# A change to a kernel

A Trainium2 kernel in Tile. Each change is traced through the code before it is run; then its result is given, and at the end why.

## The inputs

From the reference program:

~~~python
D_MODEL = 1024
BATCH = 1
SEQ = 512
DEPTH = 1
DEC_BATCH = 8
DEC_SEQ = 8
PAST_LEN = 4096
PAGE_SIZE = 128
M_HEADS = 4
M_HEAD_DIM = 128
M_WIDTH = M_HEADS * M_HEAD_DIM
M_CONV = 4
M_CHUNK = 64
R_HEADS = 8
R_HEAD_DIM = 64
R_WIDTH = R_HEADS * R_HEAD_DIM
R_DECAY_LORA = 64
R_A_LORA = 64
R_GATE_LORA = 128
R_COLS = 3 * R_WIDTH + R_DECAY_LORA + R_A_LORA + R_GATE_LORA
D_FF = 2816
F_CONV = 3
PLE_DIM = 256
EPS = 1e-6
GN_EPS = 64e-5
M_QK = 0
M_V = 2 * M_WIDTH
M_O = 3 * M_WIDTH
M_I = 4 * M_WIDTH
M_F = M_I + M_HEADS
M_END = M_F + M_HEADS
R_START = M_END
R_END = R_START + R_COLS
G_START = R_END
N_IN = G_START + 2 * D_MODEL
RC_R = 0
RC_K = R_WIDTH
RC_V = 2 * R_WIDTH
RC_W = 3 * R_WIDTH
RC_A = RC_W + R_DECAY_LORA
RC_G = RC_A + R_A_LORA
kernel_name = "mlstm_rwkv7_gated_hybrid_step"
_first_inputs = setup_inputs
_narrow_inputs = setup_inputs
~~~

## The kernel

This version passes the check below. Parts that the changes do not touch are left out, as marked.

~~~python
import math
import numpy as np
import concourse.bass as bass
from concourse import mybir
F32 = mybir.dt.float32
F32R = mybir.dt.float32r
AF = mybir.ActivationFunctionType
ALU = mybir.AluOpType
AX = mybir.AxisListType
PSUM = bass.MemoryType.PSUM
DRAM = bass.MemoryType.DRAM
P = 128
D = 1024
TP = 512
NB = 8
TS = 8
T = TP + NB * TS
HF = T // 2
KD = D // P
NFF = 22
RT = 14
EPS = 1e-6
# ... lines 23 to 29 stand in the diff
                  ("m_conv_w", 32), ("m_conv_b", 8), ("m_norm_g", 4), ("r_mix", 14),
                  ("r_w0", 4), ("r_a0", 4), ("r_kk", 4), ("r_ka", 4), ("r_rk", 4),
                  ("r_ln_g", 4), ("r_ln_b", 4), ("f_conv_w", 66), ("f_conv_b", 22),
                  ("i_bias", 1), ("f_bias", 1)):
    VEC[_name] = _n
    _n += _w
NV = _n
# ... lines 37 to 43 stand in the diff
def constants():
    c = np.zeros((P, NC_), np.float32)
    def put(name, a):
# ... lines 47 to 52 stand in the diff
    strict = (j[:, None] < j[None, :]).astype(np.float32)
    incl = (j[:, None] <= j[None, :]).astype(np.float32)
    same = (j[:, None] // 8 == j[None, :] // 8).astype(np.float32)
    ra = np.concatenate([incl, strict], 1)
    ar = np.concatenate([strict, incl], 1)
    put("mk0", np.concatenate([ra, ra], 0))
    put("mk1", np.concatenate([ar, ar], 0))
    ras = np.concatenate([incl * same, strict * same], 1)
# ... lines 61 to 74 stand in the diff
    st0 = ExitStack()
    def pool(stack, name, bufs=1, space=None, **kw):
# ... lines 77 to 79 left out
    with st0:
        cp = pool(st0, "const")
# ... lines 82 to 88 stand in the diff
        cst = cp.tile([P, NC_], F32, name="cst")
        def vcol(name, k=0, rows=P):
            return vec[0:rows, VEC[name] + k:VEC[name] + k + 1]
        def cc(name, w=P, rows=P, off=0):
            a = CST[name] + off
            return cst[0:rows, a:a + w]
        ident = cc("ident")
        ones = cc("ones")
        def wload(src, nk, m=P, pl=None, tags=("wh", "wl"), bufs=3):
            pl = pl or wp
            wr = wp.tile([P, 4, P], F32, tag="wr", name="wr", bufs=4)
            wh = pl.tile([P, 4, P], F32R, tag=tags[0], name="wh", bufs=bufs)
            wl = pl.tile([P, 4, P], F32R, tag=tags[1], name="wl", bufs=bufs)
            SY.dma_start(wr[:, 0:nk, 0:m], src)
# ... lines 103 to 115 stand in the diff
            if ws is None:
                ws = wpieces(src, n, m)
            if halves:
# ... lines 119 to 133 stand in the diff
        def split(pl, tag, src, bufs=1, scale=None):
            xh = pl.tile([P, T], F32R, tag=tag + "h", name=tag + "h", bufs=bufs)
            xl = pl.tile([P, T], F32R, tag=tag + "l", name=tag + "l", bufs=bufs)
            S.copy(xh, src)
            V.tensor_tensor(xl, src, xh, ALU.subtract)
            return xh, xl
# ... lines 140 to 145 left out
        def to_rows(pl, cols, g, tag, pt="m"):
            bc = pl.tile([P, 5, P], F32, tag=tag, name="bc")
# ... lines 148 to 154 left out
        def rms_half(pl, acc, hf, pt="m"):
# ... lines 156 to 179 left out
        def norm_half(pl, xt, acc, hf, gname, out, pt="m"):
# ... lines 181 to 197 left out
        stX = ExitStack()
# ... lines 199 to 203 left out
        d_y = [dr.tile([P, T], F32, name=f"d_y{m}") for m in range(8)]
# ... lines 205 to 220 left out
        mp = pool(stM, "mlstm", side="right", reuse_waits="tile")
        rp = pool(stR, "rwkv", reuse_waits="tile")
        def zeroed(pl, shape, name, val=0.0, dt=F32):
            t = pl.tile(shape, dt, name=name)
            G.memset(t, val)
            return t
# ... lines 227 to 230 left out
        m0 = mp.tile([4, NB], F32, name="m0")
# ... lines 232 to 235 left out
        omix = dv[:, 0:14]
        V.tensor_scalar(omix, vec[:, VEC["r_mix"]:VEC["r_mix"] + 14], -1.0, 1.0, ALU.mult, ALU.add)
# ... lines 238 to 249 left out
        def r_tile(j, tag, bufs=1):
            pss = dense(I["w_in"][j], xs1, halves=j == 12)
            zr = rp.tile([P, 585], F32, tag="zr", name="zr", bufs=2)
            G.memset(zr[:, 0:1], 0.0)
            zs = smp(zr, 1)
            G.tensor_copy(zs[:, :, 0], sts[:, j, :])
# ... lines 256 to 268 stand in the diff
        xgd = r_tile(13, "xgd")
        S.activation(xgd, xgd, AF.Tanh, scale=0.5)
        V.tensor_scalar(xgd, xgd, 0.5, 0.5, ALU.mult, ALU.add)
# ... lines 272 to 275 left out
        NPP = 1
        scr = [[dr.tile([18, 4160], F32, name=f"scr{i}{a}") for a in "qt"] for i in range(2)]
        zt = rp.tile([P, 585], F32, tag="zr", name="zscr", bufs=2)
        G.memset(zt, 0.0)
        for a in scr:
# ... lines 281 to 303 stand in the diff
                c = slice(hf * HF, (hf + 1) * HF)
                pw, pa = bank("r"), bank("r")
                TE.matmul(pw[:, 0:HF], lw[0:64, :], xwa[0:64, c], start=True, stop=True)
                TE.matmul(pa[:, 0:HF], lw[64:128, :], xwa[64:128, c], start=True, stop=True)
                S.activation(sp[:, c], pw[:, 0:HF], AF.Tanh, bias=hw0[:, p:p + 1], scale=0.5)
                S.activation(tha[:, c], pa[:, 0:HF], AF.Tanh, bias=ha0[:, p:p + 1], scale=0.5)
# ... lines 310 to 316 stand in the diff
            S.activation(Wp[:, :, 1:65], cs[:, 0:TP].rearrange("p (c x) -> p c x", c=8), AF.Exp, scale=sc)
            S.activation(Ws[:, :, 1:9], cs[:, TP:T].rearrange("p (c x) -> p c x", c=8), AF.Exp, scale=sc)
            winv = rp.tile([P, T], F32, tag="t4", name="winv")
            S.activation(winv, cs, AF.Exp, scale=-sc)
            sq = rp.tile([P, T], F32, tag="t2", name="sq")
# ... lines 322 to 326 left out
            for w, c, m in token_blocks():
                TE.matmul(pm[0:m, 2 * w:2 * w + 2], sq[:, c], cc("bones")[:, 0:128:64], start=True, stop=True)
            V.tensor_scalar(kc[:, 0:4, :], pm[:, 0:8].rearrange("p (w g) -> p w g", g=2), 1e-24, None, ALU.max)
# ... lines 330 to 340 stand in the diff
                return W[:, 0:520].rearrange("p (i s x) -> p i s x", i=4, s=2)[:, :, :, o:o + 64], Ws[:, :, o:o + 8]
            def put(t, inner, a, b, bs=None):
                d, ds = slots(t, inner)
                V.tensor_tensor(d, pr(a), b if bs is not None else pr(b), ALU.mult)
                if bs is None:
                    V.tensor_tensor(ds, a[:, TP:T], b[:, TP:T], ALU.mult)
                else:
                    V.tensor_tensor(ds.rearrange("p (b x) -> p b x", b=NB), a[:, TP:T].rearrange("p (b x) -> p b x", b=NB), bs, ALU.mult)
# ... lines 349 to 352 left out
            na = rp.tile([P, T], F32, tag="t2", name="na")
            V.tensor_scalar(na, tha, -0.5, -0.5, ALU.mult, ALU.add)
            V.tensor_tensor(na, na, winv, ALU.mult)
            put(BK, 1, nkk, na)
            k2 = rp.tile([P, T], F32, tag="t1", name="k2")
# ... lines 358 to 371 stand in the diff
                TE.matmul(out, BK[r, c * P:(c + 1) * P], AR[r, c * P:(c + 1) * P], start=True, stop=True)
            for par in range(2):
                pms = [bank("r"), bank("r")]
# ... lines 375 to 377 left out
                Gd = (G0, G1)[par]
                mk = cc(f"mk{par}").unsqueeze(1).to_broadcast([P, 4, P])
                for h in range(2):
                    V.tensor_tensor(Gd[:, h, 0:4, :], pms[h].rearrange("p (i x) -> p i x", i=4), mk, ALU.mult)
            pms = [bank("r"), bank("r")]
# ... lines 383 to 466 stand in the diff
            pmv = pm.rearrange("p (w x) -> p w x", w=4)
            S.copy(UV[0:64, 0:8:2, :], pmv[0:64])
# ... lines 469 to 595 stand in the diff
                S.activation(xf[:, c], pss[hf][32:36, 0:HF], AF.Identity, bias=vcol("f_bias", 0, 4))
            S.activation(t1, xf, AF.Abs)
            S.activation(t1, t1, AF.Exp, scale=-1.0)
# ... lines 599 to 627 left out
            s0 = mp.tile([4, NB], F32, name="s0")
# ... lines 629 to 631 left out
            V.tensor_tensor(s0x, cc("s0sel", 32, 4).rearrange("p (h b) -> p h b", h=4),
                            s0.unsqueeze(1).to_broadcast([4, 4, NB]), ALU.mult)
# ... lines 634 to 642 left out
            S.copy(colt[0:64, 4], pm[0:64, 0:P].rearrange("p (g x) -> p g x", g=4)[:, :, 0:4])
            for r, n0, n1 in ((slice(0, P), 0, 4), (slice(0, 64), 4, 5)):
                V.tensor_scalar(colt[r, n0:n1, 1, :], colt[r, n0:n1, 1, :], 0.5, None, ALU.mult)
# ... lines 646 to 652 stand in the diff
            evac_pad(z, pss, 3)
            G.tensor_copy(o_mconv[:, j, 0:3], z[:, TP:TP + 3])
            G.tensor_copy(o_mconv[:, j, 3:27].rearrange("p (b x) -> p b x", b=NB), zs[:, :, TS:TS + 3])
            y = mp.tile([P, 600], F32, tag="zy", name="zy", bufs=1)
            def w(i):
                return vcol("m_conv_w", 8 * i + j)
# ... lines 659 to 665 stand in the diff
            def sv(t):
                return t[:, TP:600].rearrange("p (b x) -> p b x", b=NB)[:, :, 3:11]
# ... lines 668 to 672 left out
        def mlstm_head(h):
            q = qk_tile(h, "q")
            k = qk_tile(4 + h, "k")
            pss = dense(I["w_in"][RT + 8 + h], xs1)
            v = mp.tile([P, T], F32, tag="zy", name="v", bufs=1)
# ... lines 678 to 690 left out
            og = mp.tile([P, T], F32, tag="og", name="og", bufs=1)
# ... lines 692 to 711 left out
            V.tensor_tensor(Es, pM[0:64, 0:64], cc("msmp", 64, 64), ALU.add)
# ... lines 713 to 715 left out
            QM = mp.tile([P, NB * 72], F32, tag="hn", name="QM")
# ... lines 717 to 733 left out
            hn = mp.tile([P, 5, P], F32, tag="hn", name="hn")
# ... lines 735 to 790 left out
        def gate(i):
            pss = dense(I["w_in"][RT + 16 + 8 * (i % 2) + i // 2], xs1)
            th = mp.tile([P, T], F32, tag="gst", name="gst", bufs=2)
            for hf in range(2):
                S.activation(th[:, hf * HF:(hf + 1) * HF], pss[hf][:, 0:HF], AF.Tanh, scale=0.5)
# ... lines 796 to 805 stand in the diff
            SY.dma_start(y, d_y[k])
            return split(pl, f"y{k % 4}", y)
        def gated(m, ab, xs, out):
            pss = dense(I["w_br"][m, :, 4 * ab:4 * ab + 4, :], xs)
            th = gp.tile([P, T], F32, tag="th", name="th", bufs=3)
# ... lines 811 to 825 left out
        for m in range(8):
# ... lines 827 to 829 left out
            xh = bp.tile([P, T], F32R, name=f"mgh{m}")
            xl = bp.tile([P, T], F32R, name=f"mgl{m}")
            S.activation(xh, yb, AF.Copy, scale=0.5)
# ... lines 833 to 839 stand in the diff
        for m in range(8):
# ... lines 841 to 867 left out
        for hf in range(2):
# ... lines 869 to 910 left out
        for hf in range(2):
# ... lines 912 to 921 left out
        for hf in range(2):
# ... lines 923 to 941 left out
def pack(i):
# ... lines 943 to 968 left out
    for n, c in VEC.items():
        if n in ("i_bias", "f_bias"):
            vec[0:4, c] = a["m_" + n][0]
        else:
            t = a[n].reshape(-1, P).T
# ... lines 974 to 979 stand in the diff
    o["st_m"] = np.ascontiguousarray(a["state_mlstm_m"][0].T)
# ... lines 981 to 983 left out
    S = a["state_rwkv_S"][0].reshape(NB, 4, 2, 64, 64)
# ... lines 985 to 1007 left out
def kernel(**inputs):
# ... lines 1009 to 1011 left out
    arrays = pack(inputs)
# ... lines 1013 to 1019 stand in the diff
~~~

## The check

Each version is built for the chip and then run in the instruction-level simulator with its race detector on. The run must end, and the outputs must be finite and agree with the reference within bounds. A version can fail by a data race, a semaphore race, a deadlock, NaN or inf, wrong values, a read of memory that it has not written, or a refusal by the build. The simulator fills memory that was never written with NaN and refuses most reads of bytes that still belong to an earlier tile. Tile gives a tile its slot at its first write; tiles of one tag take their slots in the order in which the code first writes them, while other ready work may be reordered; a deadlock over slots is found when the kernel is built.

## Change 1, to the kernel above

~~~diff
--- before.py
+++ after.py
@@ -23,7 +23,7 @@
 GN_EPS = 64e-5
 KSC = 128.0 ** -0.5
 DEC = math.exp(-0.5)
-PLAN = "r0 m0 g0 g1 r1 m1 g2 g3 r2 m2 g4 g5 r3 m3 g6 g7 g8 g9 g10 g11 g12 g13 g14 g15".split()
+PLAN = "x0 a0 b0 x1 a1 s0 c0 m0 b1 g0 g1 x2 a2 s1 c1 m1 b2 g2 g3 x3 a3 s2 c2 m2 b3 g4 g5 s3 c3 m3 g6 g7 g8 g9 g10 g11 g12 g13 g14 g15".split()
 VEC = {}
 _n = 0
 for _name, _w in (("norm1_g", 8), ("norm2_g", 8), ("ple_norm_g", 8), ("final_norm_g", 8),
@@ -37,7 +37,7 @@
 CST = {}
 _n = 0
 for _name, _w in (("ident", 128), ("ones", 128), ("bones", 128), ("mk0", 128), ("mk1", 128),
-                  ("mk2", 128), ("bmask", 8), ("msmp", 64), ("sel", 512), ("s0sel", 32)):
+                  ("mk2", 128), ("bmask", 8), ("msmp", 64), ("s0sel", 32), ("ident2", 64)):
     CST[_name] = _n
     _n += _w
 NC_ = _n
@@ -47,6 +47,7 @@
         c[:a.shape[0], CST[name]:CST[name] + a.shape[1]] = a
     put("ident", np.eye(P))
     put("ones", np.ones((P, P)))
+    put("ident2", np.concatenate([np.eye(64), np.eye(64)], 0))
     i = np.arange(P)
     put("bones", (i[:, None] // 64 == i[None, :] // 64).astype(np.float32))
     j = np.arange(64)
@@ -61,14 +62,16 @@
     put("mk2", np.concatenate([ras, ras], 0))
     put("bmask", ((i[:, None] % 64) // 8 == np.arange(8)[None, :]).astype(np.float32))
     put("msmp", (1.0 - incl * same) * np.float32(1e30))
-    sel = np.zeros((36, 4, P), np.float32)
     s0s = np.zeros((4, 4, 8), np.float32)
     for h in range(4):
-        sel[h, h] = sel[32 + h, h] = 1.0
         s0s[h, h] = 1.0
-    put("sel", sel.reshape(36, 512))
     put("s0sel", s0s.reshape(4, 32))
     return c
+def selectors():
+    sel = np.zeros((36, 4, P), np.float32)
+    for h in range(4):
+        sel[h, h] = sel[32 + h, h] = 1.0
+    return sel.reshape(36, 512)
 def build(tc, nc, I, O):
     from contextlib import ExitStack
     V, S, G, TE, SY = nc.vector, nc.scalar, nc.gpsimd, nc.tensor, nc.sync
@@ -82,7 +85,7 @@
         wp = pool(st0, "wts")
         ps = pool(st0, "ps", space=PSUM)
         dr = pool(st0, "dram", space=DRAM)
-        nbufs = {"d": 4, "r": 2, "m": 2}
+        nbufs = {"d": 3, "r": 2, "s": 1, "m": 2}
         def bank(tag="m", name="pm"):
             return ps.tile([P, 512], F32, tag=tag, name=name, bufs=nbufs[tag])
         vec = cp.tile([P, NV], F32, name="vec")
@@ -103,13 +106,6 @@
             S.copy(wh[:, 0:nk, 0:m], wr[:, 0:nk, 0:m])
             V.tensor_tensor(wl[:, 0:nk, 0:m], wr[:, 0:nk, 0:m], wh[:, 0:nk, 0:m], ALU.subtract)
             return wh, wl
-        def mm3(pss, wh, wl, j, m, xh, xl, start, stop):
-            for hf in range(2):
-                TE.matmul(pss[hf][0:m, 0:HF], wh[:, j, 0:m], xh[:, hf * HF:(hf + 1) * HF], start=start, stop=False)
-            for hf in range(2):
-                TE.matmul(pss[hf][0:m, 0:HF], wh[:, j, 0:m], xl[:, hf * HF:(hf + 1) * HF], start=False, stop=False)
-            for hf in range(2):
-                TE.matmul(pss[hf][0:m, 0:HF], wl[:, j, 0:m], xh[:, hf * HF:(hf + 1) * HF], start=False, stop=stop)
         def dense(src, xs, m=P, tag="d", halves=False, ws=None):
             pss = [bank(tag, "pd") for _ in range(2)]
             n = len(xs)
@@ -119,15 +115,16 @@
                 for hf in range(2):
                     dense_half(pss[hf], ws, xs, hf, m)
             else:
-                for k in range(n):
-                    mm3(pss, ws[k // 4][0], ws[k // 4][1], k % 4, m, xs[k][0], xs[k][1], k == 0, k == n - 1)
+                for k0 in range(0, n, 4):
+                    for hf in range(2):
+                        dense_half(pss[hf], ws, xs, hf, m, range(k0, min(n, k0 + 4)))
             return pss
         def wpieces(src, n, m=P, pl=None, tags=("wh", "wl"), bufs=3):
             return [wload(src[:, k0:min(n, k0 + 4), :], min(4, n - k0), m, pl, tags, bufs) for k0 in range(0, n, 4)]
-        def dense_half(pm, ws, xs, hf, m=P):
+        def dense_half(pm, ws, xs, hf, m=P, ks=None):
             c = slice(hf * HF, (hf + 1) * HF)
             n = len(xs)
-            for k in range(n):
+            for k in ks or range(n):
                 wh, wl = ws[k // 4]
                 for i, (w, x) in enumerate(((wh, xs[k][0]), (wh, xs[k][1]), (wl, xs[k][0]))):
                     TE.matmul(pm[0:m, 0:HF], w[:, k % 4, 0:m], x[:, c], start=k == 0 and i == 0, stop=k == n - 1 and i == 2)
@@ -256,13 +253,12 @@
             evac_pad(zr, pss, 1)
             G.tensor_copy(o_shift[:, j, 0:1], zr[:, TP:TP + 1])
             G.tensor_copy(o_shift[:, j, 1:9], zs[:, :, TS])
-            tm = rp.tile([P, 584], F32, tag="zt", name="zt", bufs=1)
-            S.activation(tm, zr[:, 1:585], AF.Copy, scale=omix[:, j:j + 1])
             xm = rp.tile([P, T], F32, tag=tag, name=tag, bufs=bufs)
-            V.scalar_tensor_tensor(xm[:, 0:TP], zr[:, 0:TP], vcol("r_mix", j), tm[:, 0:TP], ALU.mult, ALU.add)
-            V.scalar_tensor_tensor(
-                xm[:, TP:T].rearrange("p (b x) -> p b x", b=NB), zs[:, :, 0:TS], vcol("r_mix", j),
-                tm[:, TP:584].rearrange("p (b x) -> p b x", b=NB)[:, :, 1:9], ALU.mult, ALU.add)
+            xms = xm[:, TP:T].rearrange("p (b x) -> p b x", b=NB)
+            S.activation(xm[:, 0:TP], zr[:, 1:TP + 1], AF.Copy, scale=omix[:, j:j + 1])
+            S.activation(xms, zs[:, :, 1:9], AF.Copy, scale=omix[:, j:j + 1])
+            V.scalar_tensor_tensor(xm[:, 0:TP], zr[:, 0:TP], vcol("r_mix", j), xm[:, 0:TP], ALU.mult, ALU.add)
+            V.scalar_tensor_tensor(xms, zs[:, :, 0:TS], vcol("r_mix", j), xms, ALU.mult, ALU.add)
             return xm
         xwa = r_tile(12, "xwa")
         S.activation(xwa[0:64, :], xwa[0:64, :], AF.Tanh)
@@ -281,23 +277,18 @@
             for t in a:
                 SY.dma_start(t.rearrange("g x -> (g x)").rearrange("(p y) -> p y", y=585), zt)
         def whole(t, par):
-            return t[10 * par:10 + 8 * par, 0:4096].rearrange("g (s t) -> s g t", t=64)
+            return t[8 * par:min(18, 8 * par + 8), 0:4096].rearrange("g (s t) -> s g t", t=64)
         def blocks16(t):
             return t.rearrange("g (b x) -> g b x", x=1040)[:, :, 0:1024].rearrange("g b (s y) -> g b s y", y=64)[:, :, :, 0:16]
         WP = [zeroed(rp, [P, 592], f"WP_{i}", 1.0) for i in range(NPP)]
         YT = [zeroed(rp, [P, 5, P], f"YT_{i}") for i in range(NPP)]
-        SD = [zeroed(rp, [P, P], f"SD_{i}") for i in range(2)]
-        def rwkv_pair(p):
-            pb = p % NPP
-            xr = r_tile(p, "xr")
-            xk = r_tile(4 + p, "xk")
-            xv = r_tile(8 + p, "xv")
-            S0C = rp.tile([P, NB, 64], F32, tag="S0C", name="S0C")
-            SY.dma_start(S0C, I["st_S"][p])
+        pairs = [{} for _ in range(4)]
+        def rwkv_in(p):
+            pairs[p]["x"] = [r_tile(4 * i + p, t) for i, t in enumerate(("xr", "xk", "xv"))]
+        def rwkv_prep(p):
+            xr, xk, xv = pairs[p]["x"]
             lw = rp.tile([P, P], F32, tag="lw", name="lw")
             SY.dma_start(lw, I["lora_wa"][:, p * P:(p + 1) * P])
-            lg = rp.tile([P, P], F32, tag="lg", name="lg")
-            SY.dma_start(lg, I["lora_g"][:, p * P:(p + 1) * P])
             sp = rp.tile([P, T], F32, tag="t1", name="sp")
             tha = rp.tile([P, T], F32, tag="t3", name="tha")
             for hf in range(2):
@@ -310,7 +301,7 @@
             V.tensor_scalar(sp, sp, 1.0, None, ALU.add)
             cs = rp.tile([P, T], F32, tag="t2", name="cs")
             V.tensor_tensor_scan(cs, rmask, sp, 0.0, ALU.mult, ALU.add)
-            W = WP[pb]
+            W = WP[0]
             Wp = W[:, 0:520].rearrange("p (c x) -> p c x", c=8)
             Ws = W[:, 520:592].rearrange("p (c x) -> p c x", c=8)
             sc = -0.5 * DEC
@@ -330,11 +321,11 @@
             V.tensor_scalar(kc[0:64, 4, :], pm[0:64, 8:10], 1e-24, None, ALU.max)
             inv_sqrt(kc.rearrange("p w g -> p (w g)"), 10)
             scale_rows(nkk, xk, nkk_v[:, p:p + 1], to_rows(rp, kc, 2, "t2", "r"))
-            AR = rp.tile([P, 9 * P], F32, tag="AR", name="AR")
+            wl = rp.tile([P, 16], F32, tag="wl16", name="wl16", bufs=2)
+            G.tensor_copy(wl[:, 0:8], Wp[:, :, 64])
+            G.tensor_copy(wl[:, 8:16], Ws[:, :, 8])
+            AR = rp.tile([P, 9 * P], F32, tag="AR", name="AR", bufs=2)
             BK = rp.tile([P, 9 * P], F32, tag="BK", name="BK")
-            def slots(t, inner):
-                a = t[:, 0:1024].rearrange("p (i s x) -> p i s x", i=4, s=4)
-                return (a[:, :, 1:3, :] if inner else a[:, :, 0:4:3, :]), t[:, 1024 + 64 * inner:1024 + 64 * inner + 64]
             def pr(t):
                 return t[:, 0:TP].rearrange("p (i s x) -> p i s x", i=4, s=2)
             def Wv(o):
@@ -358,14 +349,15 @@
             S.activation(k2, tha, AF.Identity, scale=hka[:, p:p + 1], bias=oka[:, p:p + 1])
             V.tensor_tensor(k2, k2, xk, ALU.mult)
             put(BK, 0, k2, winv)
-            bon = rp.tile([P, T], F32, tag="bon", name="bon")
+            bon = rp.tile([P, T], F32, tag="bon", name="bon", bufs=2)
             V.scalar_tensor_tensor(bon, xr, vcol("r_rk", p), k2, ALU.mult, ALU.mult)
             for hf in range(2):
                 c = slice(hf * HF, (hf + 1) * HF)
                 pm = bank("r")
                 TE.matmul(pm[:, 0:HF], cc("bones"), bon[:, c], start=True, stop=True)
                 V.tensor_tensor(bon[:, c], pm[:, 0:HF], xv[:, c], ALU.mult)
-            G0 = rp.tile([P, 2, 5, P], F32, tag="G0", name="G0")
+            G0 = rp.tile([P, 2, 4, P], F32, tag="G0", name="G0")
+            G4 = rp.tile([P, 2, P], F32, tag="G4", name="G4", bufs=2)
             G1 = rp.tile([P, 2, 4, P], F32, tag="G1", name="G1")
             def gmat(out, h, c):
                 r = slice(64 * h, 64 * h + 64)
@@ -383,84 +375,27 @@
             for h in range(2):
                 gmat(pms[h][:, 0:P], h, 8)
             for h in range(2):
-                V.tensor_tensor(G0[:, h, 4, :], pms[h][:, 0:P], cc("mk2"), ALU.mult)
+                V.tensor_tensor(G4[:, h, :], pms[h][:, 0:P], cc("mk2"), ALU.mult)
             sn = dr.tile([18, 4160], F32, tag="sn", name="sn", bufs=2)
             for par in range(2):
                 base = 64 * (1 - par)
                 Gd = ((G0, G1)[par]).rearrange("p h i x -> p (h i) x")
                 SY.dma_start(whole(sn, par), Gd[base:base + 64, :, base:base + 64])
-            Nt = rp.tile([72, 16, 16], F32, tag="Z", name="Nt")
+            SY.dma_start(whole(sn, 2), G4[64:128, :, 64:128])
+            Nt = rp.tile([72, 16, 16], F32, tag="Nt", name="Nt")
             SY.dma_start(Nt, blocks16(sn))
-            Qd = rp.tile([72, 16, 16], F32, tag="Qd", name="Qd")
-            G.memset(Qd, 0.0)
-            G.memset(Qd.rearrange("q s t -> q (s t)")[:, 0:256:17], 1.0)
-            prd = rp.tile([72, 256], F32, tag="Z2", name="prd")
-            for t in range(1, 16):
-                pv = prd[:, 0:t * t].rearrange("q (j s) -> q j s", j=t)
-                V.tensor_tensor(pv, Qd[:, 0:t, 0:t], Nt[:, 0:t, t].unsqueeze(1).to_broadcast([72, t, t]), ALU.mult)
-                V.tensor_reduce(Qd[:, 0:t, t], pv, AX.X, ALU.add)
-            Td = rp.tile([72, 16, 16], F32, tag="Td", name="Td")
-            V.tensor_copy(Td, Qd.rearrange("q s t -> q t s"))
-            sq_, st_ = scr[p % 2]
-            SY.dma_start(blocks16(sq_), Qd)
-            SY.dma_start(blocks16(st_), Td)
-            Q = rp.tile([P, 2, 5, 64], F32, tag="QS", name="Q")
-            TT = rp.tile([P, 2, 4, 64], F32, tag="TS", name="TT")
-            X1 = rp.tile([P, 8, 64], F32, tag="Z2", name="X1")
-            G.memset(X1, 0.0)
-            for par in range(2):
-                base = 64 * (1 - par)
-                rows = slice(base, base + 64)
-                if par == 0:
-                    SY.dma_start(Q[rows].rearrange("p h i x -> p (h i) x"), whole(sq_, 0))
-                    for h in range(2):
-                        SY.dma_start(TT[rows, h], whole(st_, 0)[:, 5 * h:5 * h + 4, :])
-                else:
-                    for h in range(2):
-                        SY.dma_start(Q[rows, h, 0:4], whole(sq_, 1)[:, 4 * h:4 * h + 4, :])
-                    SY.dma_start(TT[rows].rearrange("p h i x -> p (h i) x"), whole(st_, 1))
-                for u in range(2):
-                    o = base + 32 * u
-                    Gd = (G0, G1)[par]
-                    G.tensor_copy(X1[o:o + 16].rearrange("p (h i) x -> p h i x", h=2)[:, :, :, 32 * u + 16:32 * u + 32],
-                                  Gd[o:o + 16, :, 0:4, o + 16:o + 32])
-            def each(fn):
-                for n in range(8):
-                    for par in range(2):
-                        fn(n, n // 4, n % 4, par, 64 * (1 - par))
-            pz = bank("r").rearrange("p (n x) -> p n x", n=8)
-            each(lambda n, h, i, par, b: TE.matmul(pz[b:b + 64, n, :], X1[b:b + 64, n, :], TT[b:b + 64, h, i, :], start=True, stop=True))
-            Z = rp.tile([P, 8, 64], F32, tag="Z", name="Z")
-            S.copy(Z, pz)
-            pq = bank("r").rearrange("p (n x) -> p n x", n=8)
-            each(lambda n, h, i, par, b: TE.matmul(pq[b:b + 64, n, :], Z[b:b + 64, n, :], Q[b:b + 64, h, i, :], start=True, stop=True))
-            pt = bank("r").rearrange("p (n x) -> p n x", n=16)
-            each(lambda n, h, i, par, b: TE.matmul(pt[b:b + 32, n, :], Q[b:b + 32, h, i, 0:32], Z[b:b + 32, n, 0:32], start=True, stop=True))
-            V.tensor_tensor(Q[:, :, 0:4, :], Q[:, :, 0:4, :], pq.rearrange("p (h i) x -> p h i x", h=2), ALU.add)
-            for par in range(2):
-                b = 64 * (1 - par)
-                V.tensor_tensor(TT[b:b + 32, :, :, 0:32], TT[b:b + 32, :, :, 0:32],
-                                pt[b:b + 32, 0:8, :].rearrange("p (h i) x -> p h i x", h=2), ALU.add)
-            pz = bank("r").rearrange("p (n x) -> p n x", n=16)
-            each(lambda n, h, i, par, b: TE.matmul(pz[b + 32:b + 64, n, :], (G0, G1)[par][b:b + 32, h, i, b + 32:b + 64],
-                                                   TT[b:b + 32, h, i, 0:32], start=True, stop=True))
-            Z2 = rp.tile([P, 8, 32], F32, tag="Z2", name="Z2")
-            for par in range(2):
-                b = 64 * (1 - par)
-                S.copy(Z2[b + 32:b + 64], pz[b + 32:b + 64, 0:8, :])
-            pq = bank("r").rearrange("p (n x) -> p n x", n=16)
-            each(lambda n, h, i, par, b: TE.matmul(pq[b:b + 32, n, :], Z2[b + 32:b + 64, n, :], Q[b + 32:b + 64, h, i, 32:64], start=True, stop=True))
-            for par in range(2):
-                b = 64 * (1 - par)
-                S.copy(Q[b:b + 32, :, 0:4, 32:64], pq[b:b + 32, 0:8, :].rearrange("p (h i) x -> p h i x", h=2))
-            BT = rp.tile([P, 9, P], F32, tag="BT", name="BT")
-            for c0 in (0, 4, 8):
+            BT = rp.tile([P, 8, P], F32, tag="BT", name="BT")
+            B8 = rp.tile([P, P], F32, tag="B8", name="B8", bufs=2)
+            for c0 in (0, 4):
                 pm = bank("r")
-                n = min(4, 9 - c0)
-                for c in range(c0, c0 + n):
+                for c in range(c0, c0 + 4):
                     TE.transpose(pm[:, (c - c0) * P:(c - c0 + 1) * P], BK[:, c * P:(c + 1) * P], ident)
-                S.copy(BT[:, c0:c0 + n, :], pm[:, 0:n * P].rearrange("p (c x) -> p c x", c=n))
-            UV = rp.tile([P, 9, P], F32, tag="UV", name="UV")
+                S.copy(BT[:, c0:c0 + 4, :], pm.rearrange("p (c x) -> p c x", c=4))
+            pm = bank("r")
+            TE.transpose(pm[:, 0:P], BK[:, 1024:1152], ident)
+            S.copy(B8, pm[:, 0:P])
+            UV = rp.tile([P, 8, P], F32, tag="UV", name="UV")
+            U8 = rp.tile([P, P], F32, tag="U8", name="U8", bufs=2)
             pm = bank("r")
             for w in range(4):
                 TE.transpose(pm[:, w * P:(w + 1) * P], xv[:, w * P:(w + 1) * P], ident)
@@ -469,127 +404,244 @@
             S.copy(UV[64:128, 1:8:2, :], pmv[64:128])
             pm = bank("r")
             TE.transpose(pm[0:64, 0:P], xv[:, TP:T], ident)
-            S.copy(UV[0:64, 8, :], pm[0:64, 0:P])
-            Y = YT[pb]
-            for c in range(9):
-                par = c % 2
-                i = c // 2
-                Gd = (G0, G1)[par]
-                hi = 64 * (1 - par)
-                lo = 64 * par
-                px = bank("r")[:, 0:P]
-                if c == 8:
-                    pa = bank("r")
-                    arv = AR[:, 1024:1152].rearrange("p (s b x) -> p b s x", s=2, b=NB)
-                    for b in range(NB):
-                        for h in range(2):
-                            f = slice(64 * h, 64 * h + 64)
-                            TE.matmul(pa[f, 16 * b:16 * b + 16], S0C[f, b, :], arv[f, b], start=True, stop=True)
-                    XT = rp.tile([P, 2, NB, 8], F32, tag="SW", name="XT", bufs=2)
-                    S.copy(XT.rearrange("p s b x -> p b s x"), pa[:, 0:P].rearrange("p (b s x) -> p b s x", b=NB, s=2))
-                    TE.matmul(px, XT.rearrange("p s b x -> p (s b x)"), ident, start=True, stop=True)
-                elif c > 0:
-                    TE.matmul(px, AR[:, c * P:(c + 1) * P], SD[c % 2], start=True, stop=True)
-                Xs = rp.tile([P, P], F32, tag="Xs", name="Xs", bufs=2)
+            S.copy(U8[0:64, :], pm[0:64, 0:P])
+            XA = rp.tile([P, 8, P], F32, tag="BK", name="XA")
+            for c0 in (0, 4):
+                pm = bank("r")
+                for c in range(c0, c0 + 4):
+                    TE.transpose(pm[:, (c - c0) * P:(c - c0 + 1) * P], AR[:, c * P:(c + 1) * P], ident)
+                pv = pm.rearrange("p (i q x) -> p i q x", i=2, q=2)
+                for par in range(2):
+                    b = 64 * (1 - par)
+                    for h in range(2):
+                        i0 = 4 * h + c0 // 2
+                        S.copy(XA[b:b + 64, i0:i0 + 2, 64:128], pv[b:b + 64, :, par, 64 * h:64 * h + 64])
+            px = bank("r").rearrange("p (n x) -> p n x", n=8)
+            each(lambda n, h, i, par, b: TE.matmul(
+                px[b:b + 64, n, :], (G0, G1)[par][64 - b:128 - b, h, i, b:b + 64],
+                UV[64 - b:128 - b, 2 * i + par, 64 * h:64 * h + 64], start=True, stop=True))
+            S.copy(XA[:, :, 0:64], px)
+            pairs[p].update(AR=AR, wl=wl, bon=bon, G0=G0, G1=G1, G4=G4, Nt=Nt, BT=BT, B8=B8, UV=UV, U8=U8, XA=XA)
+        def each(fn):
+            for n in range(8):
+                for par in range(2):
+                    fn(n, n // 4, n % 4, par, 64 * (1 - par))
+        def slots(t, inner):
+            a = t[:, 0:1024].rearrange("p (i s x) -> p i s x", i=4, s=4)
+            return (a[:, :, 1:3, :] if inner else a[:, :, 0:4:3, :]), t[:, 1024 + 64 * inner:1024 + 64 * inner + 64]
+        def rwkv_mid(p):
+            AR, wl, G0, G1, Nt, BT, UV, XA = (pairs[p][n] for n in ("AR", "wl", "G0", "G1", "Nt", "BT", "UV", "XA"))
+            Qd = rp.tile([72, 16, 16], F32, tag="Qd", name="Qd")
+            G.memset(Qd, 0.0)
+            G.memset(Qd.rearrange("q s t -> q (s t)")[:, 0:256:17], 1.0)
+            prd = rp.tile([72, 256], F32, tag="prd", name="prd")
+            for t in range(1, 16):
+                pv = prd[:, 0:t * t].rearrange("q (j s) -> q j s", j=t)
+                V.tensor_tensor(pv, Qd[:, 0:t, 0:t], Nt[:, 0:t, t].unsqueeze(1).to_broadcast([72, t, t]), ALU.mult)
+                V.tensor_reduce(Qd[:, 0:t, t], pv, AX.X, ALU.add)
+            Td = rp.tile([72, 16, 16], F32, tag="Td", name="Td")
+            V.tensor_copy(Td, Qd.rearrange("q s t -> q t s"))
+            sq_, st_ = scr[p % 2]
+            SY.dma_start(blocks16(st_), Td)
+            SY.dma_start(blocks16(sq_), Qd)
+            Q = rp.tile([P, 2, 4, 64], F32, tag="QS", name="Q")
+            TT = rp.tile([P, 2, 4, 64], F32, tag="TS", name="TT")
+            X1 = rp.tile([P, 8, 64], F32, tag="Z2", name="X1")
+            G.memset(X1, 0.0)
+            for par in range(2):
+                b = 64 * (1 - par)
+                SY.dma_start(TT[b:b + 64].rearrange("p h i x -> p (h i) x"), whole(st_, par))
+            for par in range(2):
+                b = 64 * (1 - par)
+                SY.dma_start(Q[b:b + 64].rearrange("p h i x -> p (h i) x"), whole(sq_, par))
+            Q4 = rp.tile([P, 2, 64], F32, tag="Q4", name="Q4", bufs=2)
+            SY.dma_start(Q4[64:128], whole(sq_, 2))
+            for par in range(2):
+                for u in range(2):
+                    o = 64 * (1 - par) + 32 * u
+                    G.tensor_copy(X1[o:o + 16].rearrange("p (h i) x -> p h i x", h=2)[:, :, :, 32 * u + 16:32 * u + 32],
+                                  (G0, G1)[par][o:o + 16, :, 0:4, o + 16:o + 32])
+            pz = bank("s").rearrange("p (n x) -> p n x", n=8)
+            each(lambda n, h, i, par, b: TE.matmul(pz[b:b + 64, n, :], X1[b:b + 64, n, :], TT[b:b + 64, h, i, :], start=True, stop=True))
+            Z = rp.tile([P, 8, 64], F32, tag="Z", name="Z")
+            S.copy(Z, pz)
+            pt = bank("s").rearrange("p (n x) -> p n x", n=16)
+            each(lambda n, h, i, par, b: TE.matmul(pt[b:b + 32, n, :], Q[b:b + 32, h, i, 0:32], Z[b:b + 32, n, 0:32], start=True, stop=True))
+            for par in range(2):
+                b = 64 * (1 - par)
+                V.tensor_tensor(TT[b:b + 32, :, :, 0:32], TT[b:b + 32, :, :, 0:32],
+                                pt[b:b + 32, 0:8, :].rearrange("p (h i) x -> p h i x", h=2), ALU.add)
+            pq = bank("s").rearrange("p (n x) -> p n x", n=8)
+            each(lambda n, h, i, par, b: TE.matmul(pq[b:b + 64, n, :], Z[b:b + 64, n, :], Q[b:b + 64, h, i, :], start=True, stop=True))
+            V.tensor_tensor(Q, Q, pq.rearrange("p (h i) x -> p h i x", h=2), ALU.add)
+            pz = bank("s").rearrange("p (n x) -> p n x", n=16)
+            each(lambda n, h, i, par, b: TE.matmul(pz[b + 32:b + 64, n, :], (G0, G1)[par][b:b + 32, h, i, b + 32:b + 64],
+                                                   TT[b:b + 32, h, i, 0:32], start=True, stop=True))
+            Z2 = rp.tile([P, 8, 32], F32, tag="Z2", name="Z2")
+            for par in range(2):
+                b = 64 * (1 - par)
+                S.copy(Z2[b + 32:b + 64], pz[b + 32:b + 64, 0:8, :])
+            pq = bank("s").rearrange("p (n x) -> p n x", n=16)
+            each(lambda n, h, i, par, b: TE.matmul(pq[b:b + 32, n, :], Z2[b + 32:b + 64, n, :], Q[b + 32:b + 64, h, i, 32:64], start=True, stop=True))
+            for par in range(2):
+                b = 64 * (1 - par)
+                S.copy(Q[b:b + 32, :, 0:4, 32:64], pq[b:b + 32, 0:8, :].rearrange("p (h i) x -> p h i x", h=2))
+            At = rp.tile([P, 8, 64], F32, tag="At", name="At")
+            for h in range(2):
+                pu = bank("s").rearrange("p (i x) -> p i x", i=4)
+                for i in range(4):
+                    for par in range(2):
+                        b = 64 * (1 - par)
+                        TE.matmul(pu[b:b + 64, i, :], Q[b:b + 64, h, i, :], XA[b:b + 64, 4 * h + i, :], start=True, stop=True)
+                for par in range(2):
+                    b = 64 * (1 - par)
+                    S.copy(UV[b:b + 64, par:8:2, 64 * h:64 * h + 64], pu[b:b + 64, :, 0:64])
+                V.tensor_copy(At[:, 4 * h:4 * h + 4, :], pu[:, :, 64:128])
+            def quads(fn):
+                for i in range(4):
+                    for x in range(2):
+                        for par in range(2):
+                            fn((x + par) % 2, i, par, 64 * (1 - par), 64 * ((x + par) % 2))
+            Y = YT[0]
+            for h in range(2):
+                f = slice(64 * h, 64 * h + 64)
+                py = bank("s").rearrange("p (i x) -> p i x", i=8)
+                for i in range(4):
+                    for par in range(2):
+                        TE.matmul(py[64 * par:64 * par + 64, i, :], (G0, G1)[par][:, h, i, 64 * par:64 * par + 64], UV[:, 2 * i + par, f], start=True, stop=True)
+                V.tensor_copy(Y[:, 0:4, f], py[:, 0:4, :])
+            pm = bank("s").rearrange("p (c x) -> p c x", c=8)
+            quads(lambda h, i, par, b, f: TE.matmul(
+                pm[f:f + 64, 2 * i + par, :], At[b:b + 64, 4 * h + i, :], (G0, G1)[par][b:b + 64, h, i, 64 - b:128 - b], start=True, stop=True))
+            RT_ = rp.tile([P, 8, 64], F32, tag="Rt", name="Rt")
+            V.tensor_tensor(RT_.rearrange("p (i s) x -> p i s x", i=4), pm.rearrange("p (i s) x -> p i s x", i=4), slots(AR, 0)[0], ALU.add)
+            WL = wl[:, 0:8].unsqueeze(2).to_broadcast([P, 8, 64])
+            pn = bank("s").rearrange("p (c x) -> p c x", c=8)
+            for c in range(8):
                 for h in range(2):
                     f = slice(64 * h, 64 * h + 64)
-                    TE.matmul(px[hi:hi + 64, f], Gd[lo:lo + 64, h, i, hi:hi + 64], UV[lo:lo + 64, c, f], start=c == 0, stop=True, skip_group_check=c > 0)
-                xr_ = slice(hi, hi + 64) if c == 0 else slice(0, P)
-                V.tensor_copy(Xs[xr_, :], px[xr_, :])
-                pu = bank("r")[:, 0:P]
+                    TE.matmul(pn[f, c, :], BT[:, c, f], UV[:, c, f], start=True, stop=True)
+            Ns = rp.tile([P, 8, 64], F32, tag="Ns", name="Ns")
+            V.tensor_tensor(Ns, pn, WL, ALU.mult)
+            pm = bank("s").rearrange("p (c x) -> p c x", c=8)
+            quads(lambda h, i, par, b, f: TE.matmul(
+                pm[f:f + 64, 2 * i + par, :], At[b:b + 64, 4 * h + i, :], BT[b:b + 64, 2 * i + par, f:f + 64], start=True, stop=True))
+            MT = rp.tile([P, 8, 64], F32, tag="MT", name="MT")
+            V.tensor_tensor(MT, pm, cc("ident2", 64).unsqueeze(1).to_broadcast([P, 8, 64]), ALU.add)
+            pairs[p].update(MT=MT, Ns=Ns, RT=RT_, Q4=Q4)
+        def rwkv_smp(p):
+            AR, wl, G4, B8, U8, Q4 = (pairs[p][n] for n in ("AR", "wl", "G4", "B8", "U8", "Q4"))
+            Y4 = rp.tile([64, P], F32, tag="Y4", name="Y4", bufs=2)
+            S0C = rp.tile([P, NB, 64], F32, tag="S0C", name="S0C")
+            SY.dma_start(S0C, I["st_S"][p])
+            pa = bank("r")
+            arv = AR[:, 1024:1152].rearrange("p (s b x) -> p b s x", s=2, b=NB)
+            for b in range(NB):
                 for h in range(2):
                     f = slice(64 * h, 64 * h + 64)
-                    TE.matmul(pu[hi:hi + 64, f], Q[hi:hi + 64, h, i, :], Xs[hi:hi + 64, f], start=True, stop=True)
-                S.copy(UV[hi:hi + 64, c, :], pu[hi:hi + 64, :])
-                py = bank("r")[:, 0:P]
+                    TE.matmul(pa[f, 16 * b:16 * b + 16], S0C[f, b, :], arv[f, b], start=True, stop=True)
+            XT = rp.tile([P, 2, NB, 8], F32, tag="XT", name="XT")
+            S.copy(XT.rearrange("p s b x -> p b s x"), pa[:, 0:P].rearrange("p (b s x) -> p b s x", b=NB, s=2))
+            px = bank("r")[:, 0:P]
+            TE.matmul(px, XT.rearrange("p s b x -> p (s b x)"), ident, start=True, stop=True)
+            for h in range(2):
+                f = slice(64 * h, 64 * h + 64)
+                TE.matmul(px[64:128, f], G4[0:64, h, 64:128], U8[0:64, f], start=False, stop=True, skip_group_check=True)
+            Xs = rp.tile([P, P], F32, tag="Xs", name="Xs")
+            V.tensor_copy(Xs, px)
+            pu = bank("r")[:, 0:P]
+            for h in range(2):
+                f = slice(64 * h, 64 * h + 64)
+                TE.matmul(pu[64:128, f], Q4[64:128, h, :], Xs[64:128, f], start=True, stop=True)
+            S.copy(U8[64:128, :], pu[64:128, :])
+            py = bank("r")[:, 0:P]
+            for h in range(2):
+                f = slice(64 * h, 64 * h + 64)
+                TE.matmul(py[0:64, f], G4[:, h, 0:64], U8[:, f], start=True, stop=True)
+            V.tensor_tensor(Y4, py[0:64, :], Xs[0:64, :], ALU.add)
+            pS = bank("r")
+            for h in range(2):
+                f = slice(64 * h, 64 * h + 64)
+                UVM = rp.tile([P, NB, 64], F32, tag="UVM", name="UVM")
+                V.tensor_tensor(UVM, U8[:, f].unsqueeze(1).to_broadcast([P, NB, 64]),
+                                cc("bmask", 8).unsqueeze(2).to_broadcast([P, NB, 64]), ALU.mult)
+                TE.matmul(pS[f, :], B8[:, f], UVM, start=True, stop=True)
+            V.tensor_tensor(S0C, S0C, pS.rearrange("p (b x) -> p b x", b=NB), ALU.add)
+            V.tensor_tensor(S0C, S0C, wl[:, 8:16].unsqueeze(2).to_broadcast([P, NB, 64]), ALU.mult)
+            SY.dma_start(O["o_S_s"][p], S0C)
+            pairs[p]["Y4"] = Y4
+        def rwkv_out(p):
+            wl, bon, MT, Ns, RT_, Y4 = (pairs[p][n] for n in ("wl", "bon", "MT", "Ns", "RT", "Y4"))
+            Y = YT[0]
+            G.tensor_copy(Y[0:64, 4, :], Y4)
+            lg = rp.tile([P, P], F32, tag="lg", name="lg")
+            SY.dma_start(lg, I["lora_g"][:, p * P:(p + 1) * P])
+            Sa = rp.tile([P, 9, 64], F32, tag="Sa", name="Sa")
+            V.tensor_copy(Sa[:, 1, :], Ns[:, 0, :])
+            for c in range(1, 8):
+                pS = bank("s")
                 for h in range(2):
                     f = slice(64 * h, 64 * h + 64)
-                    TE.matmul(py[lo:lo + 64, f], Gd[:, h, i, lo:lo + 64], UV[:, c, f], start=True, stop=True)
-                if c == 0:
-                    V.tensor_copy(Y[lo:lo + 64, i, :], py[lo:lo + 64, :])
-                else:
-                    V.tensor_tensor(Y[lo:lo + 64, i, :], py[lo:lo + 64, :], Xs[lo:lo + 64, :], ALU.add)
-                if c < 8:
-                    pS = bank("r")[:, 0:P]
-                    TE.matmul(pS, BT[:, c, :], UV[:, c, :], start=True, stop=True)
-                    if c == 7:
-                        Sn = rp.tile([P, 64], F32, tag="So", name="So")
-                    else:
-                        Sn = SD[(c + 1) % 2]
-                    wl = W[:, c * 65 + 64:c * 65 + 65]
-                    if c > 0:
-                        SW = rp.tile([P, P], F32, tag="SW", name="SW", bufs=2)
-                        S.activation(SW, SD[c % 2], AF.Copy, scale=wl)
-                    for h in range(2):
-                        f = slice(64 * h, 64 * h + 64)
-                        o = Sn[f, f] if c < 7 else Sn[f, :]
-                        if c == 0:
-                            V.tensor_scalar(o, pS[f, f], wl[f], None, ALU.mult)
-                        else:
-                            V.scalar_tensor_tensor(o, pS[f, f], wl[f], SW[f, f], ALU.mult, ALU.add)
-                    if c == 7:
-                        SY.dma_start(O["o_S_p"][p], Sn)
-                else:
-                    pS = bank("r")
-                    for h in range(2):
-                        f = slice(64 * h, 64 * h + 64)
-                        UVM = rp.tile([P, NB, 64], F32, tag=f"t{4 + h}", name="UVM")
-                        V.tensor_tensor(UVM, UV[:, 8, f].unsqueeze(1).to_broadcast([P, NB, 64]),
-                                        cc("bmask", 8).unsqueeze(2).to_broadcast([P, NB, 64]), ALU.mult)
-                        TE.matmul(pS[f, :], BT[:, 8, f], UVM, start=True, stop=True)
-                    pv = pS.rearrange("p (b x) -> p b x", b=NB)
-                    V.tensor_tensor(S0C, S0C, pv, ALU.add)
-                    V.tensor_tensor(S0C, S0C, Ws[:, :, 8:9].to_broadcast([P, NB, 64]), ALU.mult)
-                    SY.dma_start(O["o_S_s"][p], S0C)
+                    TE.matmul(pS[f, 0:64], MT[f, c, :], Sa[f, c, :], start=True, stop=True)
+                V.scalar_tensor_tensor(Sa[:, c + 1, :], pS[:, 0:64], wl[:, c:c + 1], Ns[:, c, :], ALU.mult, ALU.add)
+            SY.dma_start(O["o_S_p"][p], Sa[:, 8, :])
+            for h in range(2):
+                f = slice(64 * h, 64 * h + 64)
+                py = bank("s").rearrange("p (i x) -> p i x", i=8)
+                for c in range(1, 8):
+                    TE.matmul(py[64 * (c % 2):64 * (c % 2) + 64, c // 2, :], RT_[f, c, :], Sa[f, c, :], start=True, stop=True)
+                V.tensor_tensor(Y[64:128, 0, f], Y[64:128, 0, f], py[64:128, 0, :], ALU.add)
+                V.tensor_tensor(Y[:, 1:4, f], Y[:, 1:4, f], py[:, 1:4, :], ALU.add)
             Yg = Y.rearrange("p w (h x) -> p (w h) x", h=2)
             s1 = rp.tile([P, 10], F32, tag="s1", name="s1")
             V.tensor_reduce(s1, Yg, AX.X, ALU.add)
             V.tensor_scalar(s1, s1, 1.0 / 64, None, ALU.mult)
             V.tensor_tensor(Yg, Yg, s1.unsqueeze(2).to_broadcast([P, 10, 64]), ALU.subtract)
-            yq = rp.tile([P, 10, 64], F32, tag="t3", name="yq")
+            yq = rp.tile([P, 10, 64], F32, tag="Sa", name="yq")
             S.activation(yq, Yg, AF.Square)
             s2 = rp.tile([P, 10], F32, tag="s2", name="s2")
             V.tensor_reduce(s2, yq, AX.X, ALU.add)
             V.tensor_scalar(s2, s2, 1.0 / 64, GN_EPS, ALU.mult, ALU.add)
             inv_sqrt(s2, 10)
             V.tensor_tensor(Yg, Yg, s2.unsqueeze(2).to_broadcast([P, 10, 64]), ALU.mult)
-            yc = rp.tile([P, T], F32, tag="yc", name="yc")
-            pm = bank("r")
+            pm = bank("s")
             for w in range(4):
                 TE.transpose(pm[:, w * P:(w + 1) * P], Y[:, w, :], ident)
-            S.activation(yc[:, 0:TP], pm, AF.Identity, scale=vcol("r_ln_g", p), bias=vcol("r_ln_b", p))
-            pm = bank("r")
+            V.scalar_tensor_tensor(bon[:, 0:TP], pm, vcol("r_ln_g", p), bon[:, 0:TP], ALU.mult, ALU.add)
+            pm = bank("s")
             TE.transpose(pm[:, 0:64], Y[0:64, 4, :], ident[0:64, 0:64])
-            S.activation(yc[:, TP:T], pm[:, 0:64], AF.Identity, scale=vcol("r_ln_g", p), bias=vcol("r_ln_b", p))
-            V.tensor_tensor(yc, yc, bon, ALU.add)
+            V.scalar_tensor_tensor(bon[:, TP:T], pm[:, 0:64], vcol("r_ln_g", p), bon[:, TP:T], ALU.mult, ALU.add)
             for hf in range(2):
                 c = slice(hf * HF, (hf + 1) * HF)
-                pm = bank("r")
+                pm = bank("s")
                 TE.matmul(pm[:, 0:HF], lg, xgd[:, c], start=True, stop=True)
-                V.tensor_tensor(yc[:, c], pm[:, 0:HF], yc[:, c], ALU.mult)
-            SY.dma_start(d_y[4 + p], yc)
+                V.scalar_tensor_tensor(bon[:, c], bon[:, c], vcol("r_ln_b", p), pm[:, 0:HF], ALU.add, ALU.mult)
+            SY.dma_start(d_y[4 + p], bon)
         rowm = mp.tile([4, T], F32, tag="kt", name="rowm")
         G.memset(rowm, 1.0)
         G.memset(rowm[:, 0:1], 0.0)
         G.memset(rowm[:, TP:T].rearrange("p (b x) -> p b x", b=NB)[:, :, 0], 0.0)
-        rown = mp.tile([4, T], F32, tag="hn", name="rown")
+        rown = mp.tile([4, T], F32, tag="zq", name="rown", bufs=1)
         G.memset(rown, 0.0)
         G.memset(rown[:, 0:1], -1e30)
         G.memset(rown[:, TP:T].rearrange("p (b x) -> p b x", b=NB)[:, :, 0], -1e30)
-        RQ = zeroed(mp, [P, T], "RQ")
+        RQ = mp.tile([P, T], F32, tag="gst", name="RQ", bufs=2)
+        G.memset(RQ, 0.0)
         Mrow = mp.tile([36, T], F32R, name="Mrow")
         selr = mp.tile([36, 512], F32R, name="selr")
         colt = mp.tile([P, 5, 4, 4], F32, name="colt")
         s0b = mp.tile([P, 32], F32, name="s0b")
         V1 = [zeroed(mp, [P, 5, 129], f"V1_{i}", 1.0) for i in range(1)]
         def mlstm_rows():
-            S.copy(selr, cst[0:36, CST["sel"]:CST["sel"] + 512])
+            sel = mp.tile([36, 512], F32, tag="zy", name="sel")
+            SY.dma_start(sel, I["sel"])
+            S.copy(selr, sel)
             pss = dense(I["w_if"], xs1, 64)
             def row(name):
                 return mp.tile([4, T], F32, tag=name, name=name)
             def srow(t):
                 return t[:, TP:T].rearrange("p (b x) -> p b x", b=NB)
-            li, xf, bc, t1, t2 = row("q"), row("k"), row("og"), row("zy"), row("zth")
+            li, xf, bc, t1, t2 = row("q"), row("k"), row("og"), row("zy"), row("hn")
             for hf in range(2):
                 c = slice(hf * HF, (hf + 1) * HF)
                 S.activation(li[:, c], pss[hf][0:4, 0:HF], AF.Identity, bias=vcol("i_bias", 0, 4))
@@ -646,7 +698,7 @@
                 V.tensor_scalar(colt[r, n0:n1, 3, :], colt[r, n0:n1, 3, :], 0.5 * KSC, None, ALU.mult)
         def qk_tile(j, tag):
             pss = dense(I["w_in"][RT + j], xs1)
-            z = mp.tile([P, 603], F32, tag="zq", name="zq", bufs=2)
+            z = mp.tile([P, 603], F32, tag="zq", name="zq", bufs=1)
             G.memset(z[:, 0:3], 0.0)
             zs = smp(z, 3)
             G.tensor_copy(zs[:, :, 0:3], stm[:, j, :].rearrange("p (b x) -> p b x", b=NB))
@@ -659,7 +711,7 @@
             S.activation(y, z[:, 3:603], AF.Identity, scale=w(3), bias=vcol("m_conv_b", j))
             for i in range(3):
                 V.scalar_tensor_tensor(y, z[:, i:i + 600], w(i), y, ALU.mult, ALU.add)
-            th = mp.tile([P, 600], F32, tag="zth", name="zth", bufs=1)
+            th = mp.tile([P, 600], F32, tag="hn", name="zth", bufs=1)
             S.activation(th, y, AF.Tanh, scale=0.5)
             o = mp.tile([P, T], F32, tag=tag, name=tag, bufs=1)
             V.scalar_tensor_tensor(o[:, 0:TP], th[:, 0:TP], 1.0, y[:, 0:TP], ALU.add, ALU.mult)
@@ -796,10 +848,11 @@
             SY.dma_start(d_th[i], th)
         mlstm_rows()
         for step in PLAN:
-            (rwkv_pair, mlstm_head, gate)["rmg".index(step[0])](int(step[1:]))
+            (rwkv_in, rwkv_prep, rwkv_mid, rwkv_smp, rwkv_out, mlstm_head, gate)["xabscmg".index(step[0])](int(step[1:]))
         SY.dma_start(O["o_shift"], o_shift)
         SY.dma_start(O["o_mconv"], o_mconv)
         stM.close()
+        stX.close()
         gp = pool(stG, "mrg", side="right", reuse_waits="tile")
         def load_split(pl, k):
             y = gp.tile([P, T], F32, tag="yin", name="yin", bufs=2)
@@ -833,7 +886,6 @@
             V.scalar_tensor_tensor(xl, yb, 0.5, xh, ALU.mult, ALU.subtract)
             mgs.append((xh, xl))
         stG.close()
-        stX.close()
         stF = ExitStack()
         rpool = pool(stF, "res", side="right", reuse_waits="tile")
         x1 = []
@@ -974,6 +1026,7 @@
             vec[:, c:c + t.shape[1]] = t
     o["vec"] = vec
     o["cst"] = constants()
+    o["sel"] = selectors()
     o["st_mconv"] = np.ascontiguousarray(a["state_mlstm_conv"][0].transpose(2, 0, 1).reshape(KD, P, 24).transpose(1, 0, 2))
     o["st_fconv"] = np.ascontiguousarray(a["state_ffn_conv"][0].transpose(2, 0, 1).reshape(NFF, P, 16).transpose(1, 0, 2))
     o["st_shift"] = np.ascontiguousarray(a["state_rwkv_shift"][0].T.reshape(RT, P, NB).transpose(1, 0, 2))
@@ -1013,7 +1066,7 @@
     nc = _bacc.Bacc("TRN2", target_bir_lowering=False, num_devices=1)
     I = {k: nc.dram_tensor("i_" + k, v.shape, F32, kind="ExternalInput").ap() for k, v in arrays.items()}
     O = {k: nc.dram_tensor(k, s, F32, kind="ExternalOutput").ap() for k, s in OUTS.items()}
-    with _tile.TileContext(nc) as tc:
+    with _tile.TileContext(nc, schedule_with_timeline_sim=True) as tc:
         build(tc, nc, I, O)
     r = _run(nc, [{"i_" + k: v for k, v in arrays.items()}], core_ids=[0])
     return unpack({k: r.results[0][k] for k in OUTS})
~~~

### Trace

1. The diff, in order.
- PLAN: pair work splits into x, a, b, s, c steps.
- CST: `sel` moves to the input `I["sel"]`; `ident2` (64 columns) is added.
- PSUM tags: d 3, r 2, s 1, m 2.
- `mm3` is removed; `dense` calls `dense_half` by groups of four k.
- `r_tile`: `zt` goes, and `xm` is updated in place.
- `whole` uses rows 0:8, 8:16, 16:18.
- `rwkv_prep`: AR, wl16, bon, G4, B8 and U8 get bufs 2; XA takes tag BK.
- `rwkv_mid`, `rwkv_smp` and `rwkv_out` hold the inverse, a chunk transfer matrix, the samples, then the scan and output.
- mlstm tags: rown to zq, RQ to gst, zth and t2 to hn, sel to zy; zq has one buffer.
- `stX.close()` moves up; the scheduler gets the timeline option.

2. PSUM count: 3+2+1+2 = 8 banks, the whole memory. `dense` takes two d banks and both are evacuated by its caller, so three suffice for visible callers. The FFN's callers are in left-out lines.

3. `dense` with n=8: k0=0 gives ks 0..3 for hf 0, then hf 1; k0=4 gives 4..7. Start is true only at k=0, i=0; stop only at k=7, i=2. The halves use separate banks, so one start cannot clear the other's bits. `ks or range(n)` never sees an empty range.

4. `r_tile`: prompt values are `zr[:, 1:513]`, samples `zs[:, :, 1:9]`. The old `tm` index for sample b was 1+512+9b+1, which is the same element. ScalarE writes both parts of `xm` before VectorE updates them, and Tile tracks that dependency.

5. DRAM layout: 18*4160 = 74880 = 128*585, so `zscr` fills every scratch byte. `sn` is not zeroed, but `whole(sn,0)`, `(1)` and `(2)` write all 18 rows, columns 0:4096; `blocks16` reads at most 3*1040+15*64+16 = 4096. `G4[64:128, :, 64:128]` is [64,2,64], matching rows 16:18. No unwritten byte is read.

6. Lifetimes over PLAN. AR: a0 slot 0, a1 slot 1, s0 frees slot 0, a2 takes it, s1 frees slot 1, a3 takes it. wl16 and bon last until c and also fit: a0, a1, c0, a2. G0, G1, UV, BT, Nt and XA end in b0, before a1. MT, Ns and Rt run b0 to c0, before b1. Q4 runs b to s in two buffers. YT's single Y is written in b0 and finished in c0 before b1. XA on tag BK first writes after the BK transposes, which do not need XA. No slot cycle appears.

7. The s tag has one bank. In mid, pz is copied to Z before pt; pt is read by two adds before pq; pq is read before the next pz. pt now precedes pq, but both still use the unmodified Q, since only TT changes between them. `Q[b:b+64, h, i]` stays right. yq on tag Sa follows the last Sa matmul; its 640 elements enlarge the slot from 576.

8. XA: c0=0 fills i 0,1; c0=4 fills i 2,3. For even chunks b=64, and transposed AR rows 64:128 hold the a part; for odd, rows 0:64. px writes rows 64:128 from G rows 0:64 for even chunks and the reverse for odd. Both halves of all eight columns are written before `S.copy(XA[:, :, 0:64], px)`.

9. Algebra: pu gives U0 and At. RT is At^T G plus the r slots, ordered c=2i+s. MT is At^T B plus identity, so the state update is MT^T Sa. Sa[1]=Ns[0]; c=1 makes Sa[2], c=4 makes Sa[5], c=7 makes Sa[8], each with `wl[:, c:c+1]` and Ns carrying WL already. The output adds rows 64:128 at i=0 and all rows for i 1:4; c=1..7 write exactly those. The last product is (Y*g + bon + b)*gate, as before. Values agree.

10. PSUM operands: `MT`, `RT_`, `Ns` and both `bon` updates each have one PSUM input on VectorE, and outputs are in SBUF. GpSimd copies wl, X1 and Y4 from SBUF only. Legal.

11. Row tiles. Could two TensorE writes from different row tiles meet in a bank quadrant? Passing code's `each` has row b feeding one output half. gmat uses `pms[h]`, one bank per row tile. In `quads`, i=0 by hand, as (input rows, output rows): x=0 par=0 gives (64:128, 0:64); x=0 par=1 gives (0:64, 64:128); x=1 par=0 gives (64:128, 64:128); x=1 par=1 gives (0:64, 0:64). All go to one `pm`, a single s bank. The second and third are adjacent, come from different row tiles and both write quadrants 2 and 3; the fourth collides likewise with the first's output quadrants. This repeats for i=1..3, and again in the MT block.

12. What would order them? Both are TensorE instructions in Tile, which get queue order only. "PSUM — Partial Sum Buffer" in the Trainium skill says two TensorE writes from different row tiles of one tiling mode into one bank and quadrant raise the collision error at four or more fp32 columns. Here there are 64. No evacuation stands between second and third. `rwkv_out` differs: py is taken anew for each h, so one row tile writes it between evacuations.

13. `rwkv_smp`: px first gets a full K=128 matmul, then a K=64 matmul from rows 0:64 with start False. The first set the bits, so the second adds.

14. mlstm tags: sel is copied to selr before t1 takes zy. zth is read for q or k before QM takes hn. RQ keeps one gst slot at most, leaving one for gates. `pack` supplies "sel". Whether left-out lines use hn while t2 lives cannot be settled.

15. `stX.close()` follows the last visible xs1 reader in PLAN. Right-side order mp, stX, gp stays nested if stX is on the right, which is left out. The SBUF total cannot be formed: rp grows by many kilobytes, while mp and cst shrink.

16. Ranking: everything visible closes except the `quads` writes, two row tiles in the same bank and quadrants with nothing ordering them, met on every schedule at b0. The residual doubt is whether the race detector treats TensorE writes as ordered; the values themselves would come out right. A bank conflict in the first `rwkv_mid` is the forecast.

Verdict before the run: it fails with a data race (chance of passing: 50 in 100).

### Result

The version failed with a data race.

~~~text
PsumBankConflict: PSUM bank conflict (core 0): PE WRITE(pm_1211) and the earlier PE WRITE(pm_1211) both use PSUM bank 7, partitions 64-95, and nothing orders them: the earlier instruction is PE instruction #862 and engine PE is only synchronized with PE instructions through #858. PSUM collision: two Tensor Engine matmuls from different row tiles (stationary operands at SBUF partitions 0 and 64, tiling mode 64x64) write the same PSUM bank quadrant (partitions 64-127 and 64-127) without ordering. The PE array runs different row tiles of one tiling mode concurrently; on trn2 this is NRT error 1004 (PSUM_COLLISION) at 4 or more fp32 columns per matmul and silently wrong sums at 1-2 columns.
Prior Instruction I-1213 :  PE Matmult out=[dt.float32@pm_1211_set+32832:[[512, 64], [1, 64]]] in=[dt.float32@G1_916_set+576:[[1024, 64], [1, 64]], dt.float32@At_1166_set+256:[[512, 64], [1, 64]]] start_tensor_calc=True stop_tensor_calc=True tile_size=(64, 64) tile_position=(0, 64) 
Current Instruction I-1214 :  PE Matmult out=[dt.float32@pm_1211_set+32768:[[512, 64], [1, 64]]] in=[dt.float32@G0_914_set+66048:[[1024, 64], [1, 64]], dt.float32@At_1166_set+33024:[[512, 64], [1, 64]]] start_tensor_calc=True stop_tensor_calc=True tile_size=(64, 64) tile_position=(64, 64) 
~~~

## Trying a fix

Step 11 found it. pm_1211 is the RT block's pm: I-1213 is x=0, par=1 (At rows 0), I-1214 is x=1, par=0 (At rows 64), both writing partitions 64-127 of bank 7. The MT block repeats it; each par needs a separately evacuated bank.

~~~diff
--- before.py
+++ after.py
@@ -498,9 +498,8 @@
                     S.copy(UV[b:b + 64, par:8:2, 64 * h:64 * h + 64], pu[b:b + 64, :, 0:64])
                 V.tensor_copy(At[:, 4 * h:4 * h + 4, :], pu[:, :, 64:128])
-            def quads(fn):
+            def quads(par, fn):
                 for i in range(4):
-                    for x in range(2):
-                        for par in range(2):
-                            fn((x + par) % 2, i, par, 64 * (1 - par), 64 * ((x + par) % 2))
+                    for h in range(2):
+                        fn(h, i, par, 64 * (1 - par), 64 * h)
             Y = YT[0]
             for h in range(2):
@@ -511,9 +510,10 @@
                         TE.matmul(py[64 * par:64 * par + 64, i, :], (G0, G1)[par][:, h, i, 64 * par:64 * par + 64], UV[:, 2 * i + par, f], start=True, stop=True)
                 V.tensor_copy(Y[:, 0:4, f], py[:, 0:4, :])
-            pm = bank("s").rearrange("p (c x) -> p c x", c=8)
-            quads(lambda h, i, par, b, f: TE.matmul(
-                pm[f:f + 64, 2 * i + par, :], At[b:b + 64, 4 * h + i, :], (G0, G1)[par][b:b + 64, h, i, 64 - b:128 - b], start=True, stop=True))
             RT_ = rp.tile([P, 8, 64], F32, tag="Rt", name="Rt")
-            V.tensor_tensor(RT_.rearrange("p (i s) x -> p i s x", i=4), pm.rearrange("p (i s) x -> p i s x", i=4), slots(AR, 0)[0], ALU.add)
+            for par in range(2):
+                pm = bank("s").rearrange("p (c x) -> p c x", c=8)
+                quads(par, lambda h, i, par, b, f: TE.matmul(
+                    pm[f:f + 64, 2 * i + par, :], At[b:b + 64, 4 * h + i, :], (G0, G1)[par][b:b + 64, h, i, 64 - b:128 - b], start=True, stop=True))
+                V.tensor_tensor(RT_[:, par:8:2, :], pm[:, par:8:2, :], slots(AR, 0)[0][:, :, par, :], ALU.add)
             WL = wl[:, 0:8].unsqueeze(2).to_broadcast([P, 8, 64])
             pn = bank("s").rearrange("p (c x) -> p c x", c=8)
@@ -524,9 +524,10 @@
             Ns = rp.tile([P, 8, 64], F32, tag="Ns", name="Ns")
             V.tensor_tensor(Ns, pn, WL, ALU.mult)
-            pm = bank("s").rearrange("p (c x) -> p c x", c=8)
-            quads(lambda h, i, par, b, f: TE.matmul(
-                pm[f:f + 64, 2 * i + par, :], At[b:b + 64, 4 * h + i, :], BT[b:b + 64, 2 * i + par, f:f + 64], start=True, stop=True))
             MT = rp.tile([P, 8, 64], F32, tag="MT", name="MT")
-            V.tensor_tensor(MT, pm, cc("ident2", 64).unsqueeze(1).to_broadcast([P, 8, 64]), ALU.add)
+            for par in range(2):
+                pm = bank("s").rearrange("p (c x) -> p c x", c=8)
+                quads(par, lambda h, i, par, b, f: TE.matmul(
+                    pm[f:f + 64, 2 * i + par, :], At[b:b + 64, 4 * h + i, :], BT[b:b + 64, 2 * i + par, f:f + 64], start=True, stop=True))
+                V.tensor_tensor(MT[:, par:8:2, :], pm[:, par:8:2, :], cc("ident2", 64).unsqueeze(1).to_broadcast([P, 4, 64]), ALU.add)
             pairs[p].update(MT=MT, Ns=Ns, RT=RT_, Q4=Q4)
         def rwkv_smp(p):
~~~

Each pm now has one row tile, and the single s bank is reused only after VectorE has read all of the earlier tile, so the two row tiles are ordered. Each read takes only the four columns written. PSUM stays at 8 banks and SBUF is unchanged; two extra sequential s tiles per pair add no slot cycle. The other printed matmuls keep row tiles apart. A later fault hidden by this early stop remains the chief risk. Chance of passing: 77 in 100.

The patched version passed the check.

The pass confirms that one `pm` per `par` removes the conflict, and no later fault showed in the simulator; the patched version was not run on a chip. The patch cures the fault. It gives up any overlap of the two row tiles within the RT and MT blocks, since the second `par` waits for the first evacuation of tag "s". No run tested the MT hunk alone. Two phrases in the paragraph before that run are loose: the "four columns" are four blocks of 64 columns, and VectorE reads those blocks, which are all that was written, not all of the earlier tile.

## Why change 1 failed

The deciding rule stands in the message and on the PSUM page of the Trainium skill: different row tiles of one tiling mode may not write one bank quadrant unordered, even at disjoint columns. Tile adds nothing to queue order here. Before the change the scan went chunk by chunk in fresh `bank("r")` tiles, and no quadrant of one tile took writes from two row tiles of one tiling mode. The hazard is real on a chip too: at 64 fp32 columns the skill page gives error 1004 (not run).

The trace in hindsight. Steps 11 and 12 decided it: the hand-run of i=0 named the pair, and the queue-order rule left it open. Two small points are false. Step 4's 1+512+9b+1 is the column in `zr`; the index in `tm`, which starts at column 1 of `zr`, is 512+9b+1, and the element is the same. Step 10's "both `bon` updates" should be three statements in `rwkv_out`, on `bon[:, 0:TP]`, `bon[:, TP:T]` and `bon[:, c]`; each still has one PSUM input. The result settles step 16's doubt, since the detector does not treat such TensorE writes as ordered. Step 16's remark that the values would come out right cannot be relied on for a chip, where these writes may collide. Steps 2, 14 and 15 left points to lines not printed, and step 4 leans on the unseen `smp`; the patched version, which keeps those parts, met no failure there in the simulator.

To carry over. When a change batches matmuls of fewer than 128 input rows into one PSUM bank, list for each its input start partition and output quadrants; two row tiles of one tiling mode on one bank quadrant need a real wait or an explicit drain between them, even at disjoint columns, or separate banks or quadrants.
